# A change to a kernel

A Trainium2 kernel in raw Bass. Each change is traced through the code before it is run; then its result is given, and at the end why.

## The inputs

From the reference program:

~~~python
D_MODEL = 1024
BATCH = 1
SEQ = 1024
DEPTH = 2
HEAD_DIM = 32
SB_HEADS = 4
NSA_HEADS = 4
MOBA_HEADS = 4
Q_BLOCK = 128
SB_KTILE = 64
NSA_CMP_LEN = 32
NSA_CMP_STRIDE = 16
NSA_SEL_LEN = 64
NSA_TOP_N = 8
NSA_WINDOW = 512
MOBA_BLOCK = 256
MOBA_TOPK = 3
PEER_HEADS = 4
PEER_NKEYS = 128
PEER_N_EXPERTS = PEER_NKEYS * PEER_NKEYS
PEER_TOPK = 8
PEER_QDIM = 256
TOK_BLOCK = 128
N_BRANCHES = 3
SB_W = SB_HEADS * HEAD_DIM
NSA_W = NSA_HEADS * HEAD_DIM
MOBA_W = MOBA_HEADS * HEAD_DIM
IN_WIDTHS = (SB_W, SB_W, SB_W, NSA_W, HEAD_DIM, HEAD_DIM, HEAD_DIM, HEAD_DIM, HEAD_DIM, HEAD_DIM, 3 * NSA_HEADS, MOBA_W, HEAD_DIM, HEAD_DIM, N_BRANCHES * D_MODEL)
IN_WIDTH = sum(IN_WIDTHS)
DEEPNORM_ALPHA = (2.0 * DEPTH) ** 0.25
DEEPNORM_BETA = (8.0 * DEPTH) ** -0.25
LN_EPS = 1e-5
kernel_name = 'hybrid_sb_nsa_moba_peer_deepnorm'
_drawn_inputs = setup_inputs
def setup_inputs(seed: int = 0) -> dict:
    key = jax.random.key(seed)
    ks = jax.random.split(key, 20)
    L, D = DEPTH, D_MODEL
    nrm = lambda k, shape, s: s * jax.random.normal(k, shape, jnp.float32)
    return {
        'x': nrm(ks[0], (BATCH, SEQ, D), 1.0),
        'w_in': nrm(ks[1], (L, D, IN_WIDTH), D ** -0.5),
        'nsa_pe_k': nrm(ks[2], (L, NSA_CMP_LEN, HEAD_DIM), 0.02),
        'nsa_pe_v': nrm(ks[3], (L, NSA_CMP_LEN, HEAD_DIM), 0.02),
        'nsa_w_ck': nrm(ks[4], (L, NSA_CMP_LEN * HEAD_DIM, HEAD_DIM), (NSA_CMP_LEN * HEAD_DIM) ** -0.5),
        'nsa_w_cv': nrm(ks[5], (L, NSA_CMP_LEN * HEAD_DIM, HEAD_DIM), (NSA_CMP_LEN * HEAD_DIM) ** -0.5),
        'w_br_sb': nrm(ks[6], (L, SB_W, D), DEEPNORM_BETA * SB_W ** -0.5),
        'w_br_nsa': nrm(ks[7], (L, NSA_W, D), DEEPNORM_BETA * NSA_W ** -0.5),
        'w_br_moba': nrm(ks[8], (L, MOBA_W, D), DEEPNORM_BETA * MOBA_W ** -0.5),
        'w_out': nrm(ks[9], (L, D, D), DEEPNORM_BETA * D ** -0.5),
        'ln1_g': 1.0 + nrm(ks[10], (L, D), 0.01),
        'ln1_b': nrm(ks[11], (L, D), 0.01),
        'peer_wq': nrm(ks[12], (L, D, PEER_HEADS, PEER_QDIM), D ** -0.5),
        'peer_k1': nrm(ks[13], (L, PEER_HEADS, PEER_NKEYS, PEER_QDIM // 2), (PEER_QDIM // 2) ** -0.5),
        'peer_k2': nrm(ks[14], (L, PEER_HEADS, PEER_NKEYS, PEER_QDIM // 2), (PEER_QDIM // 2) ** -0.5),
        'peer_u': nrm(ks[15], (L, PEER_N_EXPERTS, D), D ** -0.5),
        'peer_v': nrm(ks[16], (L, PEER_N_EXPERTS, D), DEEPNORM_BETA * PEER_HEADS ** -0.5),
        'ln2_g': 1.0 + nrm(ks[17], (L, D), 0.01),
        'ln2_b': nrm(ks[18], (L, D), 0.01),
    }
def setup_inputs(seed=0):
    import zlib
    import numpy as np
    out = dict(_drawn_inputs(seed))
    spreads = {}
    factors = {'nsa_pe_k': 64.0, 'nsa_pe_v': 26.853, 'ln2_g': 9.409, 'ln2_b': 9.689}
    for name, (base, spread) in spreads.items():
        noise = np.random.default_rng([zlib.crc32(name.encode()), seed]).standard_normal(out[name].shape)
        drawn = base * np.exp(spread * noise) if base else spread * noise
        out[name] = __import__('jax').numpy.asarray(drawn.astype(out[name].dtype))
    for name, factor in factors.items():
        out[name] = (out[name] * factor).astype(out[name].dtype)
    return out
~~~

## The kernel

This version passes the check below. Parts that the changes do not touch are left out, as marked.

~~~python
from contextlib import ExitStack
import concourse.bass as bass
from concourse import mybir
F32 = mybir.dt.float32
BF16 = mybir.dt.bfloat16
I32 = mybir.dt.int32
U32 = mybir.dt.uint32
ALU = mybir.AluOpType
ACT = mybir.ActivationFunctionType
AX_X = mybir.AxisListType.X
P = 128
D = 1024
KC = D // P
SEQ = 1024
DEPTH = 2
HD = 32
NH = 4
CMP_STRIDE, CMP_LEN = 16, 32
NCMP = SEQ // CMP_STRIDE - 1
NSEL = SEQ // 64
NKEYS, TOPK, PH = 128, 8, 4
NEXP = PH * TOPK
N_EXPERTS = NKEYS * NKEYS
ALPHA = (2.0 * DEPTH) ** 0.25
LN_EPS = 1e-5
BIG = 1e30
FAR = 2.0 ** 100
NSA_SLOPES = [2.0 ** -(2 * h + 1) for h in range(NH)]
MOBA_SLOPES = [2.0 ** -(2 * h + 2) for h in range(NH)]
GT = 4
GW = GT * P
NG = DEPTH * SEQ // GW
TILES = SEQ // P
GATHER_SLOTS = 6
LATE_SLOTS = 9
ST = 2
NS = GT // ST
SECTIONS = [(g, s) for g in range(NG) for s in range(NS)]
SW = ST * P
ITEM = KC * 256
SLOT = 1024
RING = 4
GATES = 24
HALF_GATES = GATES // 2
PARTS = 4
CMP_W = KC * (2 * HD + 2)
PROJ = (2, 3, 4, 5, 1, 0)
PROJ_BANK = {2: 2, 3: 3, 4: 4, 5: 5, 1: 2, 0: 3}
C_ID, C_NTRI, C_NONE, C_PAST, C_BITS = 0, 128, 256, 384, 512
M_ID, M_NEG, M_KEEP, M_EDGE = 0, 128, 256, 384
C_W = 768
C_C = C_W + 768
C_F = C_C + 63
C_IOTA = C_F + 30
C_MH = C_IOTA + 8
C_END = C_MH + 4
C_KA = C_END
C_KC = C_KA + 2 * SEQ
C_ALL = C_KC + 64
R_POS, R_MOBA, R_BLOCK, R_SLC, R_WIN = 32, 33, 97, 113, 117
# ... lines 61 to 92 left out
UNITS = [(b, h) for h in range(NH) for b in ("win", "moba")] + [("slc", h) for h in range(NH)]
def row_chunks(u, i):
    if i < 4:
        return [(0, i + 1, 0)]
    if UNITS[u][0] == "win":
        return [(i - 4, 1, 0), (i - 3, 4, 128)]
    return [(0, i - 3, 0), (i - 3, 4, (i - 3) * P)]
def key_jobs(i):
    jobs = [[("moba", b), ("slc", b)] for b in range(i + 1)]
    near = [("win", b) for b in range(max(0, i - 4), i + 1)]
    return jobs + [near[n:n + 2] for n in range(0, len(near), 2)]
def row_steps(t, i):
    steps = [("zc", t, 0, 0.6)]
    for u in range(len(UNITS)):
        for c, (b0, nb, _) in enumerate(row_chunks(u, i)):
            steps.append(("score", t, (u, c), 0.25 + 0.15 * nb))
        if u == 1:
            steps.append(("weigh", t, 0, 0.0))
        if u == 4:
            steps.append(("turn_c", t, 0, 1.0))
        if u == 6 and i >= 4:
            steps.append(("chosen", t, 0, 0.3))
    return steps + [("log_sum", t, 0, 0.3), ("shift", t, 0, 0.3)]
def key_steps(t, i):
    jobs = key_jobs(i)
    steps = [("cmp", t, 0, 0.6)]
    for p, pair_ in enumerate(jobs):
        masked = sum(b == i or (br == "win" and b == i - 4) for br, b in pair_)
        steps.append(("keys", t, p, 0.9 * len(pair_) + 0.4 * masked))
        if p >= 1:
            steps.append(("values", t, p - 1, 1.8))
    return steps + [("values", t, len(jobs) - 1, 1.8)]
def stick_steps(t, i):
    steps = [("spread", t, 0, 0.0)] + [("stick", t, m, 0.9) for m in range(min(2, i + 1))] + [("soft", t, 0, 2.0)]
    for m in range(i + 1):
        steps.append(("suffix", t, m, 1.8))
        if m + 2 <= i:
            steps.append(("stick", t, m + 2, 0.9))
        if m >= 1:
            steps.append(("sticks", t, m - 1, 0.9))
    return steps + [("sticks", t, i, 0.9)]
def gate_steps(p):
    return [("gate", 0, (p, part), 1.72) for part in range(PARTS)]
def section_outs(s):
    out = [[("out", s, (k, part), 1.72) for part in range(PARTS)] for k in range(2 * ST)]
    return out[0] + out[1] + out[2] + [("mean", s, 0, 0.0)] + out[3][0:2] + [("norm", s, 0, 0.0)] + out[3][2:4] + [("mean", s, 1, 0.0)]
def query_steps(s, k):
    return [("query", s, (k, part), 1.72) for part in range(PARTS)]
def proj_steps(j):
    return [("proj", 0, (j, part), 1.72) for part in range(PARTS)]
def early_section():
    first = [("tanh", 0, 0, 0.0)] + [("gate", 0, (HALF_GATES, part), 0.0) for part in range(PARTS)]
    first += gate_steps(HALF_GATES + 1) + [("merge", 0, k, 1.5) for k in range(12)] + section_outs(0) + gate_steps(HALF_GATES + 2)
    second = [("norm", 0, 1, 0.0)] + gate_steps(HALF_GATES + 3)
    second += [("turn", 0, k, 1.5) for k in range(2 * ST)] + sum([query_steps(0, k) for k in range(4)], [])
    second += [("match", 0, k, 1.2) for k in range(2 * ST)] + [("route", 0, tt, 0.5) for tt in range(ST)]
    return first, second + sum([gate_steps(p) for p in range(HALF_GATES + 4, GATES)], [])
def head_steps(g):
    turns = [("hturn", 0, n, 1.5) for n in range(2 * GT)]
    proj = {j: proj_steps(j) for j in PROJ}
    vals = [("vals", 0, t, 3.3) for t in range(GT)]
    if g == 0:
        return turns + proj[2] + proj[3] + proj[4] + proj[5] + vals + proj[1] + proj[0]
    merge = [("merge", -1, k, 0.9) for k in range(12)]
    outs = section_outs(-1)
    norm = [("norm", -1, 1, 0.0)]
    turn = [("turn", -1, k, 1.5) for k in range(2 * ST)]
    query = [query_steps(-1, k) for k in range(4)]
    match = [("match", -1, k, 1.2) for k in range(2 * ST)]
    route = [("route", -1, tt, 0.5) for tt in range(ST)]
    steps = [("tanh", -1, 0, 0.0)]
    if g == NG:
        steps += merge + outs + turn[0:2] + norm + turn[2:4]
        return steps + sum(query, []) + match + route
    steps += turns[0:2]
    for n in range(6):
        steps += [merge[n], turns[2 + n]]
    steps += merge[6:8]
    for n in range(4):
        steps += [proj[2][n], merge[8 + n]]
    steps += proj[3][0:2] + outs + proj[3][2:4] + turn[0:2] + norm + proj[4] + turn[2:4] + proj[5]
    steps += sum(query, []) + vals[0:1] + match[0:2] + vals[1:2] + match[2:4] + vals[2:4] + route[0:1] + proj[1] + route[1:2] + proj[0]
    return steps
def steps_of(g):
    out = head_steps(g)
    if g == NG:
        return out
    half = g % 2
    share = [0, 5, 9, 12]
    for phase in range(GT + 1):
        streams = []
        if phase < 3:
            streams.append((0.0, sum([gate_steps(p) for p in range(share[phase], share[phase + 1])], []), 1.0))
        else:
            streams.append((0.0, early_section()[phase - 3], 0.95))
        if phase > 0:
            i = GT * half + phase - 1
            streams += [(0.0, key_steps(phase - 1, i), 1.0), (0.0, stick_steps(phase - 1, i), 1.0)]
        if phase == 0:
            streams += [(0.1, [("squeeze", 0, 0, 3.0)], 0.1), (.35, row_steps(phase, GT * half + phase), .65)]
        elif phase < GT:
            streams.append((0.0, row_steps(phase, GT * half + phase), 0.85))
        placed = []
        for n, (begin, steps, span) in enumerate(streams):
            whole, at = sum(st[3] for st in steps), 0.0
            for k, st in enumerate(steps):
                placed.append((begin + span * at / whole, n, k, st))
                at += st[3]
        out += [st for _, _, _, st in sorted(placed, key=lambda a: a[:3])]
# ... lines 202 to 204 left out
STEPS = [steps_of(g) for g in range(NG + 1)]
def ring_order():
    out = []
    for g in range(NG + 1):
        if g > 0:
            out += [("br", 2 * g - 1, b) for b in (2, 1, 0)] + [("o", 2 * g - 1, n) for n in range(4, 8)]
        if g < NG:
            out += [("v", g, h) for h in range(2)] + [("a0", g, h) for h in range(2)] + [("gate", g, n) for n in GATES_FIRST]
            out += [("br", 2 * g, b) for b in (2, 1, 0)] + [("o", 2 * g, n) for n in range(8)]
            out += [("gate", g, n) for n in GATES_NEXT] + [("q", 2 * g, n) for n in range(8)] + [("k", 2 * g)]
            out += [("gate", g, n) for n in GATES_LAST]
    return out
GATES_FIRST, GATES_NEXT, GATES_LAST = range(0, 28), range(28, 32), range(32, 2 * GATES)
RING_ORDER = ring_order()
RING_AT = {item: n for n, item in enumerate(RING_ORDER)}
HEAD_KINDS = ("hturn", "proj", "vals", "squeeze")
SECTION_KINDS = ("tanh", "merge", "out", "mean", "norm", "turn", "query", "match", "route")
ROW_KINDS = ("zc", "score", "turn_c", "chosen", "shift")
def row_numbers():
    use, read, order, reads = {}, {}, [], 0
    for g in range(NG):
        for kind, t, a, _ in STEPS[g]:
            if kind in ROW_KINDS:
                key = (kind, GT * g + t, a)
                use[key] = len(order)
                order.append(key)
                if kind != "turn_c":
                    reads += 1
                    read[key] = reads
    return use, read, order
ROW_USE, ROW_READ, ROW_ORDER = row_numbers()
def pairs_before(T):
    return sum(len(key_jobs(n % TILES)) for n in range(T))
def sb_before(T):
    i = T % TILES
    return (T // TILES) * (TILES * (TILES + 1) // 2) + i * (i + 1) // 2
BLOCKS = [(sec, table, ST * s + tt) for sec, (g, s) in enumerate(SECTIONS)
          for table, tt in (("u", 0), ("u", 1), ("v", 0), ("v", 1))]
SECTION_STEPS = 2 * ST * NEXP
ALL_STEPS = SECTION_STEPS * len(SECTIONS)
def cost(half, what):
    step, t, a, w = what
    i = GT * half + t
# ... lines 248 to 299 left out
EXPERT_US, EXPERT_AHEAD, TIGHT_AHEAD = 1.33, 3.0, -0.5
SPREAD, ROUTED, ROW_US = .8, [], 1.9
for _ in range(3):
    SHARES, ROUTED = expert_shares(ROUTED)
def row_slots():
    slots, uses, before, count, latest = [], [], [], {}, {}
# ... lines 306 to 317 left out
SUM_BLOCKS = [b for b, (sec, table, t) in enumerate(BLOCKS)
              if table == "v" and sec >= len(SECTIONS) - 2 and NEXP * (b + 1) > SHARES["rest"].start + 3]
EARLY_SUMS, DIAGS, ROUTING_ROWS = len(SUM_BLOCKS) - ST, 4, 10
def by_tensor(n):
    b, e = n // NEXP, n % NEXP
    if b in SUM_BLOCKS[:EARLY_SUMS]:
        return e < NEXP - 1 and (0 <= n - SHARES["rest"].start < ROUTING_ROWS or e % 3 == 2 and n > SHARES["rest"].start)
    return b in SUM_BLOCKS and e % 2 == 0
SUM_STEPS = [n for n in range(ALL_STEPS) if by_tensor(n)]
def rows_read_by(n):
    te = sum(m <= n for m in SUM_STEPS)
    return n + 1 - te, te
def sums_before(b):
    return sum(a < b for a in SUM_BLOCKS)
def first_and_last(b, tensor):
    own = [e for e in range(NEXP) if by_tensor(NEXP * b + e) == tensor]
    return own[0], own[-1]
WIDE_FROM = SHARES[(NG - 1, len(STEPS[NG - 1]) - 1)].stop + GATHER_SLOTS
ROW_SLOT, ROW_COUNT, ROW_BEFORE = row_slots()
def hybrid_layers(nc, consts, x_in, w_attn_a, w_attn_b, w_cmp, pe_cmp, w_merge, w_out, ln1, w_query,
                  keys, tab_u, tab_v, ln2, out):
    x_mid = nc.dram_tensor("x_mid", [SEQ, D], F32, kind="Internal").ap()
    ctx = ExitStack()
    with ctx:
        def sb(name, shape, dt=F32):
            return ctx.enter_context(nc.sbuf_tensor(name, shape, dt))
        def sem(name):
            return ctx.enter_context(nc.semaphore(name))
# ... lines 346 to 350 left out
        G = sb("G", [P, 3, NS, KC * SW])
        oT = sb("oT", [P, 3, GW])
        QA = sb("QA", [P, GT, NH * P])
        KA = sb("KA", [P, 2, SEQ])
        KN = sb("KN", [P, 64])
# ... lines 356 to 363 left out
        ln2_gb = sb("ln2_gb", [P, 2, D])
# ... lines 365 to 397 left out
        PT = [scratch[:, 0, 2048 + 1024 * b:2048 + 1024 * (b + 1)] for b in range(2)]
# ... lines 399 to 410 left out
        ps = ctx.enter_context(nc.psum_tensor("ps", [P, 8, 512], F32))
        def bank(b):
            return ps[:, b, :]
        def pair(b):
            return ps[:, b:b + 2, :].rearrange("p a n -> p (a n)")
        def v_half(t):
            return ps[:, t // 2, 256 * (t % 2):256 * (t % 2) + 236]
        def head_row(t):
            return G[:, 1 + t // 2, 0, D * (t % 2):D * (t % 2 + 1)]
        def turned(b, c, t, n=1):
            f = G[:, b, t // ST, SW * c:SW * (c + n)].rearrange("p (c n) -> p c n", c=n)
            return f[:, :, P * (t % ST):P * (t % ST + 1)]
        def row_of(b, t):
            return G[:, b, t // ST, D * (t % ST):D * (t % ST + 1)]
# ... lines 425 to 428 left out
        def row_slot(n):
            k = ROW_SLOT[n]
            return rows[:, k, :] if k < GATHER_SLOTS else late_rows[k - GATHER_SLOTS]
        def diag(j):
            return scratch[:, 1, P * (j % DIAGS):P * (j % DIAGS + 1)]
        def summed(b, hf):
            return bank(2 * (sums_before(b) % 2) + hf)
# ... lines 436 to 460 left out
        def section_columns(sec):
            return slice(SW * SECTIONS[sec][1], SW * (SECTIONS[sec][1] + 1))
        def piece(sec, kind, k):
            if SECTIONS[sec][1] > 0:
                return bank(6 + k % 2)
            return bank(6 if kind in ("merge", "out") else k % 2)
        def depth(sec, kind):
            return 1 if SECTIONS[sec][1] == 0 and kind in ("merge", "out") else 2
        def gate_bank(p):
            return bank(1 if p > HALF_GATES + 3 and p % 2 == 0 else 6)
        early, later = scratch[:, 0, 0:ITEM], scratch[:, 0, ITEM:2 * ITEM]
        last = scratch[:, 1, 2 * SEQ:4096]
        def wide(flat):
            return flat.rearrange("p (c n) -> p c n", c=KC)
        def home(item):
            if item in RING_AT:
                n = RING_AT[item]
                return wring[:, n % RING, :], item_landed[n % RING], 16 * (n // RING + 1)
            name = item[0] if len(item) == 2 else f"{item[0]}{item[2]}"
            if name == "a1":
                return wide(early), side_landed[name], 16 * (item[1] + 1)
            if name == "b":
                return wide(last[:, 0:KC * 160]), side_landed[name], 16 * (item[1] + 1)
            view = {"oh0": G[:, 0, 0, :], "oh1": later, "qh0": G[:, 1, 0, :], "qh1": G[:, 2, 0, :],
                    "qh2": G[:, 0, 0, :], "qh3": later, "k": early[:, 0:KC * P]}[name]
            return view, side_landed[name], 16 * (item[1] // NS + 1)
        def quarter(flat, width):
            return flat[:, 0:4 * width].rearrange("p (c n) -> p c n", c=4)
        def ln1_gb(sec):
            return G[:, 2, SECTIONS[sec][1], :].rearrange("p (b n) -> p b n", b=2)
        block = ctx.enter_context(nc.Block())
        @block.sync
        def _(sp):
            def used(item):
                kind, n = item[0], item[1]
                if kind == "a1":
                    sp.wait_ge(proj_done, 6 * n + 2)
                elif kind == "a0":
                    sp.wait_ge(proj_done, 6 * n + 6)
                elif kind == "v":
                    sp.wait_ge(v_done, GT * (n + 1))
                elif kind == "br":
                    sp.wait_ge(merge_done, 12 * n + 4 * (2 - item[2]) + 4)
                elif kind == "k":
                    sp.wait_ge(scores_done, 2 * ST * (n + 1))
                elif kind == "oh":
                    sp.wait_ge(out_done, 2 * ST * n + ST)
                else:
                    m, part = item[2] // PARTS, item[2] % PARTS
                    parts_done, done, twos = {"gate": (gate_part, gate_done, GATES // 2), "o": (out_part, out_done, 2),
                                              "q": (query_part, query_done, 2)}[kind]
                    if part < PARTS - 1:
                        sp.wait_ge(parts_done, (PARTS - 1) * (twos * n + m) + part + 1)
                    else:
                        sp.wait_ge(done, 2 * (twos * n + m) + 2)
            def chunks(w, lo, hi, width, h=None):
                c = slice(0, KC) if h is None else slice(KC // 2 * h, KC // 2 * (h + 1))
                return w[:, 0:KC * width].rearrange("p (c n) -> p c n", c=KC)[:, c, lo:hi]
            def load(*item):
                if item in RING_AT and RING_AT[item] >= RING:
                    used(RING_ORDER[RING_AT[item] - RING])
                view, landed, _ = home(item)
                kind, n = item[0], item[1]
                layer = n // 2 if kind in ("a1", "a0", "b", "v", "gate") else n // 4
                if kind == "a1":
                    src = chunks(w_attn_a[layer], 256, 512, 512)
                elif kind == "b":
                    src = chunks(w_attn_b[layer], 0, 160, 396)
                elif kind == "a0":
                    view, src = quarter(view, 256), chunks(w_attn_a[layer], 0, 256, 512, item[2])
                elif kind == "v":
                    view, src = quarter(view, 236), chunks(w_attn_b[layer], 160, 396, 396, item[2])
                elif kind == "br":
                    view = view.rearrange("p (f n) -> p f n", f=2)
                    src = w_merge[layer, item[2]:item[2] + 4:3, :, KC * 512:].rearrange("f p n -> p f n")
                elif kind == "k":
                    src = keys[layer]
                elif kind == "gate":
                    m, part = item[2] // PARTS % 6, item[2] % PARTS
                    src = w_merge[layer, 3 * (m % 2) + m // 2][:, SLOT * part:SLOT * (part + 1)]
                elif kind in ("oh", "qh"):
                    q = item[2]
                    src = (w_out if kind == "oh" else w_query)[layer, q // 2][:, ITEM * (q % 2):ITEM * (q % 2 + 1)]
                else:
                    m, part = item[2] // PARTS, item[2] % PARTS
                    src = (w_out if kind == "o" else w_query)[layer, m][:, SLOT * part:SLOT * (part + 1)]
                sp.dma_start(view, src).then_inc(landed, 16)
            def x_src(T):
                return (x_in if T < TILES else x_mid)[(T % TILES) * P:(T % TILES + 1) * P, :]
            def head_rows(g, t):
                T = GT * g + t
                if T >= TILES:
                    sp.wait_ge(y_stored[t], 16 * ((T - TILES) // GT + 1))
                sp.dma_start(head_row(t), x_src(T)).then_inc(row_landed[t], 16)
            def residual(sec):
                g, s_ = SECTIONS[sec]
                sp.wait_ge(x1T_free, sec + 1)
                for t in range(ST * s_, ST * (s_ + 1)):
                    sp.dma_start(row_of(1, t), x_src(GT * g + t)).then_inc(resid_landed[t], 16)
            def norm_rows(sec):
                layer = SECTIONS[sec][0] // 2
                sp.wait_ge(mixed, 2 * (sec + 1))
                sp.dma_start(ln1_gb(sec), ln1[layer].partition_broadcast(P)).then_inc(ln1_landed, 16)
            def late_section(sec):
                g = SECTIONS[sec][0]
                load("oh", sec, 1)
                residual(sec)
                if g + 1 < NG:
                    load("b", g + 1)
                    sp.dma_start(last[:, KC * 160:KC * 160 + CMP_W], w_attn_b[(g + 1) // 2, :, KC * 396:]).then_inc(cmp_landed, 16)
                for n in range(4, 8):
                    load("o", sec, n)
                norm_rows(sec)
                if g + 1 < NG:
                    sp.wait_ge(x_turned, 8 * (g + 1) + 8)
                load("qh", sec, 0)
                load("qh", sec, 1)
# ... lines 578 to 585 left out
            for g in range(NG):
                layer = g // 2
                if g > 0:
                    sp.wait_ge(oT_copied, GT * g)
                load("a1", g)
                if g > 0:
                    late_section(NS * g - 1)
                else:
                    load("b", g)
                    sp.dma_start(last[:, KC * 160:KC * 160 + CMP_W], w_attn_b[layer, :, KC * 396:]).then_inc(cmp_landed, 16)
                for h in range(2):
                    load("v", g, h)
                for h in range(2):
                    load("a0", g, h)
                if g == 0:
                    sp.dma_start(ln2_gb[:, :, :], ln2[layer].partition_broadcast(P)).then_inc(ln2_landed, 16)
                sec = NS * g
                for n in GATES_FIRST:
                    load("gate", g, n)
                for b in (2, 1, 0):
                    load("br", sec, b)
                residual(sec)
                for n in range(4):
# ... lines 609 to 617 left out
                for n in GATES_LAST:
# ... lines 619 to 624 left out
                    if n == 2 * GATES - 4:
                        sp.wait_ge(idx_ready, GT * g + ST)
                        load("oh", sec + 1, 0)
                    load("gate", g, n)
                if g + 1 < NG:
                    head_rows(g + 1, 2)
                    head_rows(g + 1, 3)
                if g == NG // DEPTH:
                    sp.wait_ge(y_ready, TILES)
                    sp.dma_start(ln2_gb[:, :, :], ln2[layer].partition_broadcast(P)).then_inc(ln2_landed, 16)
                for b in (2, 1, 0):
                    load("br", sec + 1, b)
            sp.wait_ge(oT_copied, GT * NG)
            late_section(NS * NG - 1)
        @block.gpsimd
        def _(pool):
            for b, (sec, table, t) in enumerate(BLOCKS):
# ... lines 642 to 644 left out
                for e in range(NEXP):
                    n = NEXP * b + e
                    if n == WIDE_FROM:
                        pool.wait_ge(oT_copied, GT * NG)
                    if by_tensor(ROW_BEFORE[n]):
                        pool.wait_ge(rows_summed, rows_read_by(ROW_BEFORE[n])[1])
# ... lines 651 to 657 left out
        def _(pe):
            pe.wait_ge(ident_landed, 16)
            def arrived(*item):
                view, landed, count = home(item)
                pe.wait_ge(landed, count)
                return view
            def held(*item):
                return home(item)[0]
            def weight(kind, sec, m, part, first):
                if SECTIONS[sec][1] > 0 and (kind == "q" or m == 0):
                    w = (arrived if first and part % 2 == 0 else held)(kind + "h", sec, 2 * m + part // 2)
                    return w[:, SLOT * (part % 2):SLOT * (part % 2 + 1)]
                return (arrived if first else held)(kind, sec, PARTS * m + part)
            def turn(dst, src):
                return pe.matmul(dst, src, ident[0:src.shape[0], 0:src.shape[0]], is_transpose=True,
                                 start=True, stop=True)
            def section(sec, kind, a):
# ... lines 675 to 677 left out
                if kind == "merge":
                    hf, b = a % 4 // 2, 2 - a // 4
                    if a == 0:
                        pe.wait_ge(oT_copied, GT * g + ST * (s_ + 1))
                        pe.wait_ge(gate_copied, GATES * g + (HALF_GATES + 2 if s_ == 0 else GATES))
                    if a >= deep:
                        pe.wait_ge(merged, 12 * sec + a - deep + 1)
                    w = (arrived if a % 4 == 0 else held)("br", sec, b)
                    for n in range(2):
# ... lines 687 to 689 left out
                    mm.then_inc(merge_done, 1)
                elif kind == "out":
                    k, part = a
                    t, m = ST * s_ + k % ST, k // ST
                    if part == 0:
                        if k == 0:
                            pe.wait_ge(mixed, 2 * (sec + 1))
                        if k >= deep:
                            pe.wait_ge(out_added, 2 * ST * sec + k - deep + 1)
                    w = weight("o", sec, m, part, k % ST == 0)
                    for n in range(2):
                        c = 2 * part + n
                        mm = pe.matmul(piece(sec, kind, k), turned(0, c, t)[:, 0, :], w[:, 512 * n:512 * (n + 1)],
                                       start=(c == 0), stop=(c == KC - 1))
                    if part < 3 and k % ST == ST - 1:
                        mm.then_inc(out_part, 1)
                    if part == 3:
                        mm.then_inc(out_done, 1)
                elif kind == "turn":
# ... lines 709 to 711 left out
                    if a == 0 and s_ == 0:
                        pe.wait_ge(rows_read, ROW_READ[("shift", GT * g + GT - 1, 0)])
                    if a == 1 and s_ > 0:
                        pe.wait_ge(out_added, 2 * ST * (sec + 1))
                    if a >= deep:
                        pe.wait_ge(x1T_copied, 2 * ST * sec + a - deep + 1)
                    for c in range(4):
                        kc = 4 * (a % 2) + c
                        mm = turn(piece(sec, kind, a)[:, P * c:P * (c + 1)], x1[:, t, P * kc:P * (kc + 1)])
                    mm.then_inc(x1_turned, 1)
                elif kind == "query":
                    k, part = a
                    if part == 0:
                        if k == 0:
                            pe.wait_ge(x1T_copied, 2 * ST * (sec + 1))
                        if k >= deep:
                            pe.wait_ge(query_copied, 4 * sec + k - deep + 1)
                    w = weight("q", sec, k // 2, part, k % 2 == 0)
                    for c in range(2):
# ... lines 731 to 739 left out
                elif kind == "match":
# ... lines 741 to 743 left out
                    if a >= deep:
                        pe.wait_ge(scores_copied, 2 * ST * sec + a - deep + 1)
                    w = (arrived if a == 0 else held)("k", sec)
                    for c in range(4):
# ... lines 748 to 751 left out
            def head(g, kind, a):
                half = g % 2
                if kind == "hturn":
# ... lines 755 to 759 left out
                    elif a == 0 and g > 0:
                        pe.wait_ge(oT_copied, GT * g)
                        pe.wait_ge(gate_copied, GATES * g)
                    for c in range(4):
                        mm = turn(bank(a % 4)[:, P * c:P * (c + 1)], head_row(t)[:, P * (4 * hf + c):P * (4 * hf + c + 1)])
# ... lines 765 to 818 left out
            for g in range(NG + 1):
                half = g % 2
                def row_bank(kind, T, a):
                    use = ROW_USE[(kind, T, a)]
                    if use >= 2:
                        before = ROW_ORDER[use - 2]
                        if before[0] == "turn_c":
                            pe.wait_ge(pc_copied, before[1] + 1)
                        else:
                            pe.wait_ge(rows_read, ROW_READ[before])
                    return bank(use % 2)
                for kind, t, a, _ in STEPS[g]:
                    T = GT * g + t
# ... lines 832 to 835 left out
                    elif kind == "gate":
                        p, part = a
                        k = GATES * g + p
                        if part == 0:
                            if p == 0:
                                pe.wait_ge(scores_copied, 2 * GT * g)
                            elif p == HALF_GATES + 2:
                                pe.wait_ge(out_added, 2 * ST * (NS * g + 1))
                            elif p == HALF_GATES + 4:
                                pe.wait_ge(scores_copied, 2 * ST * (NS * g + 1))
                            else:
                                pe.wait_ge(gate_copied, k - (p > HALF_GATES + 4))
                        w = (arrived if p % 2 == 0 else held)("gate", g, PARTS * (p // 2) + part)
                        for c in range(2):
                            for n in range(2):
# ... lines 851 to 891 left out
                    elif kind == "chosen":
                        pe.wait_ge(chosen_ready, 4 * (T // TILES) + i - 3)
                        z = row_bank(kind, T, a)
                        turn(z[:, 0:P], aug[:, :]).then_inc(rows_done, 1)
# ... lines 896 to 907 left out
                    elif kind == "keys":
                        jobs = key_jobs(i)[a]
                        N = pairs_before(T) + a
                        pe.wait_ge(rows_read, ROW_READ[("shift", T, 0)])
                        if N >= 1:
                            pe.wait_ge(weights_ready, N)
# ... lines 914 to 927 left out
                    elif kind == "values":
                        jobs = key_jobs(i)
                        N = pairs_before(T) + a
# ... lines 931 to 938 left out
                    elif kind == "stick":
                        M = sb_before(T) + a
# ... lines 941 to 948 left out
                    elif kind == "suffix":
                        M = sb_before(T) + a
# ... lines 951 to 965 left out
                    elif kind == "sticks":
                        M = sb_before(T) + a
# ... lines 968 to 987 left out
        def _(act):
            chain = [0]
            def after(ins):
                chain[0] += 1
                ins.then_inc(act_chain, 1)
                act.wait_ge(act_chain, chain[0])
# ... lines 994 to 1001 left out
            def expert_finish(b):
                sec, table, t = BLOCKS[b]
                T = GT * SECTIONS[sec][0] + t
                if table == "u":
                    act.wait_ge(gelu_in, T + 1)
                    nc.scalar.activation(gel[:, :], gel[:, :], ACT.Exp).then_inc(gelu_exp, 1)
                else:
                    act.wait_ge(var2_ready, T + 1)
                    after(nc.scalar.activation(mv2[:, 3:4], mv2[:, 2:3], ACT.Ln))
                    nc.scalar.activation(mv2[:, 4:5], mv2[:, 3:4], ACT.Exp, scale=-0.5).then_inc(rstd2, 1)
            def store(b):
                sec, table, t = BLOCKS[b]
                T = GT * SECTIONS[sec][0] + t
                if table == "v":
                    act.wait_ge(y_ready, T + 1)
                    dst = (x_mid if T < TILES else out)[(T % TILES) * P:(T % TILES + 1) * P, :]
                    act.dma_start(dst, x1[:, t, :]).then_inc(y_stored[t], 16)
# ... lines 1019 to 1036 left out
            def experts(g, n):
                for at in SHARES[(g, n)]:
                    expert_step(at)
            def expert_gates(sec):
                g, s_ = SECTIONS[sec]
                act.wait_ge(topk_ready, GT * g + ST * (s_ + 1))
                act_top = top[:, ST * s_:ST * (s_ + 1), :, :]
                nc.scalar.activation(act_top, act_top, ACT.Exp).then_inc(top_exp, 1)
            def section(sec, kind, a):
                g, s_ = SECTIONS[sec]
                toks = section_columns(sec)
                if kind == "tanh":
                    nc.scalar.preload_act_table_set("exp_and_others")
                    act.wait_ge(gate_copied, GATES * g + (HALF_GATES if s_ == 0 else GATES))
                    for b in (2, 1, 0):
                        raw = G[:, b, s_, :]
                        nc.scalar.activation(raw, raw, ACT.Tanh, scale=0.5).then_inc(gate_sig, 1)
                    nc.scalar.preload_act_table_set("natural_log_exp_and_others")
                elif kind == "mean":
                    T = GT * g + ST * s_ + a
                    act.wait_ge(var_ready, T + 1)
                    after(nc.scalar.activation(mv[:, a, 3:4], mv[:, a, 2:3], ACT.Ln))
                    nc.scalar.activation(mv[:, a, 4:5], mv[:, a, 3:4], ACT.Exp, scale=-0.5).then_inc(rstd, 1)
                elif kind == "turn":
                    t, hf = ST * s_ + a // 2, a % 2
# ... lines 1062 to 1064 left out
                elif kind == "query" and a[1] == 3:
                    k = a[0]
                    act.wait_ge(query_done, 4 * sec + k + 1)
                    nc.scalar.copy(G[:, 2, s_, 2 * SW * k:2 * SW * (k + 1)], piece(sec, kind, k)).then_inc(query_copied, 1)
                elif kind == "match":
                    t, hf = ST * s_ + a // 2, a % 2
# ... lines 1071 to 1130 left out
            for g in range(NG + 1):
                half = g % 2
                for n, (kind, t, a, _) in enumerate(STEPS[g]):
                    T = GT * g + t
# ... lines 1135 to 1138 left out
                    elif kind == "gate":
                        p, part = a
                        if part == PARTS - 1:
                            act.wait_ge(gate_done, GATES * g + p + 1)
                            if p == HALF_GATES:
                                act.wait_ge(idx_ready, GT * g)
                            b, kc = p % HALF_GATES // 4, 2 * (p % 4)
                            nc.scalar.copy(G[:, b, p // HALF_GATES, SW * kc:SW * (kc + 2)], gate_bank(p)).then_inc(gate_copied, 1)
                    elif kind == "zc":
                        act.wait_ge(rows_read, ROW_READ[(kind, T, a)])
# ... lines 1149 to 1174 left out
                    elif kind == "keys":
                        N = pairs_before(T) + a
                        w = 512 * len(key_jobs(i)[a])
                        act.wait_ge(keys_done, N + 1)
                        if N >= 2:
                            act.wait_ge(values_done, N - 1)
                        nc.scalar.activation(PT[N % 2][:, 0:w], pair(2)[:, 0:w], ACT.Exp, scale=-1.0).then_inc(weights_ready, 1)
                    elif kind == "spread":
                        for h in range(NH):
# ... lines 1184 to 1186 left out
                    elif kind == "stick":
                        M = sb_before(T) + a
# ... lines 1189 to 1195 left out
                    elif kind == "suffix":
                        M = sb_before(T) + a
# ... lines 1198 to 1212 left out
            for t in range(GT):
                act.wait_ge(y_stored[t], 16 * NG)
        @block.vector
        def _(dve):
            v = nc.vector
            chain = [0]
            def after(ins):
                chain[0] += 1
                ins.then_inc(dve_chain, 1)
                dve.wait_ge(dve_chain, chain[0])
# ... lines 1223 to 1233 left out
            def norm_begin(row, st, m_, ready, gb, eps):
                for h in range(2):
                    ins = v.bn_stats(st[:, h, :], row[:, 512 * h:512 * (h + 1)])
                after(ins)
                after(v.bn_aggr(m_[:, 0:2], st[:, :, :]))
                v.tensor_scalar(m_[:, 2:3], m_[:, 1:2], eps, None, ALU.add).then_inc(ready, 1)
                r3 = row.rearrange("p (c n) -> p c n", c=gb.shape[1])
                return v.scalar_tensor_tensor(out=r3, in0=r3, scalar=m_[:, 0:1], in1=gb, op0=ALU.subtract, op1=ALU.mult)
            def norm_end(row, m_, done, n, gb):
                dve.wait_ge(done, n)
                after(v.scalar_tensor_tensor(out=m_[:, 5:6], in0=m_[:, 4:5], scalar=m_[:, 4:5], in1=m_[:, 2:3],
                                             op0=ALU.mult, op1=ALU.mult))
                after(v.tensor_scalar(m_[:, 5:6], m_[:, 5:6], -0.5, 1.5, ALU.mult, ALU.add))
                after(v.tensor_tensor(m_[:, 6:7], m_[:, 5:6], m_[:, 4:5], ALU.mult))
                r3 = row.rearrange("p (c n) -> p c n", c=gb.shape[1])
                return v.scalar_tensor_tensor(out=r3, in0=r3, scalar=m_[:, 6:7], in1=gb, op0=ALU.mult, op1=ALU.add)
            def gelu_finish(g, t):
                T = GT * g + t
                dve.wait_ge(gelu_exp, T + 1)
                after(v.tensor_scalar(gel[:, :], gel[:, :], 1.0, None, ALU.add))
                after(v.reciprocal(gel[:, :], gel[:, :]))
                after(v.tensor_tensor(wts[:, t, :], dots[:, t, :], gel[:, :], ALU.mult))
                ins = v.tensor_tensor(wts[:, t, :], wts[:, t, :], gw[:, GT * (g % 2) + t, :], ALU.mult)
                if g == NG - 1 and t >= GT - len(SUM_BLOCKS):
                    ins.then_inc(weights_set, 1)
                else:
                    after(ins)
            def expert_finish(b):
                sec, table, t = BLOCKS[b]
                g = SECTIONS[sec][0]
                if table == "u":
                    gelu_finish(g, t)
                else:
                    norm_end(x1[:, t, :], mv2, rstd2, GT * g + t + 1, ln2_gb[:, 1:2, :]).then_inc(y_ready, 1)
            def expert_step(n):
                b, e = n // NEXP, n % NEXP
# ... lines 1270 to 1289 left out
                else:
# ... lines 1291 to 1297 left out
                    if e == NEXP - 1:
                        dve.wait_ge(row_used, rows_read_by(n)[0])
                        if b in SUM_BLOCKS:
# ... lines 1301 to 1305 left out
                            dve.wait_ge(sums_added, sums_before(b) + 1)
                        dve.wait_ge(ln2_landed, 16 * (g // 2 + 1))
                        after(norm_begin(y, stats2, mv2, var2_ready, ln2_gb[:, 0:1, :], LN_EPS / ALPHA ** 2))
                if n == ALL_STEPS - 1:
                    expert_finish(b)
            def experts(g, n):
                for at in SHARES[(g, n)]:
                    expert_step(at)
            def weigh_compressed(T):
                t, i = T % GT, T % TILES
                nct = 8 * i + 7
                dve.wait_ge(zc_exp, T + 1)
                after(v.tensor_scalar(rden[:, 0:NH], den[:, 12:16], 1e-30, None, ALU.max))
                after(v.reciprocal(rden[:, 0:NH], rden[:, 0:NH]))
                dve.wait_ge(gates_ready, T // GT + 1)
                after(v.tensor_tensor(rden[:, NH:2 * NH], rden[:, 0:NH], gates[:, t, :], ALU.mult))
                if T >= 1:
                    dve.wait_ge(pc_copied, T)
                v.tensor_tensor(zcn[:, :, 0:nct], zc[:, :, 0:nct], rden[:, NH:2 * NH].unsqueeze(2).to_broadcast([P, NH, nct]),
                                ALU.mult).then_inc(zcn_ready, 1)
# ... lines 1326 to 1336 left out
                def tap(o):
                    return pg[:, o:o + 4 * (NSEL - 1) + 1:4]
# ... lines 1339 to 1347 left out
            def spread_rows(use, t, lo):
                return v.tensor_tensor(QA[lo:lo + 32, t, :].rearrange("p (h q) -> p h q", h=NH),
                                       bank(use % 2)[lo:lo + 32, 0:P].unsqueeze(1).to_broadcast([32, NH, P]),
                                       cst[lo:lo + 32, C_MH:C_MH + NH].unsqueeze(2).to_broadcast([32, NH, P]), ALU.mult)
# ... lines 1352 to 1394 left out
            def expert_gates(sec):
                g, s_ = SECTIONS[sec]
                t0 = ST * s_
                dve.wait_ge(top_exp, sec + 1)
                rows_ = top[:, t0:t0 + ST, :, :].rearrange("p t h k -> p (t h) k")
                sums = topsum[:, PH * t0:PH * (t0 + ST)]
                after(v.tensor_reduce(sums, rows_, AX_X, ALU.add))
                after(v.reciprocal(sums, sums))
                after(v.tensor_scalar(sums, sums, 1.0 / ALPHA, None, ALU.mult))
                n = GT * (g % 2) + t0
                after(v.tensor_tensor(gw[:, n:n + ST, :].rearrange("p t (h k) -> p (t h) k", h=PH), rows_,
                                      sums.unsqueeze(2).to_broadcast([P, ST * PH, TOPK]), ALU.mult))
            def section(sec, kind, a):
                g, s_ = SECTIONS[sec]
                toks = section_columns(sec)
                if kind == "merge":
                    k, bi, pc = 12 * sec + a, a // 4, a % 4
                    b, kc = 2 - bi, 2 * pc
                    dve.wait_ge(gate_sig, 3 * sec + bi + 1)
                    dve.wait_ge(merge_done, k + 1)
                    eb = G[:, b, s_, SW * kc:SW * (kc + 2)]
                    v.scalar_tensor_tensor(out=eb, in0=eb, scalar=1.0, in1=piece(sec, kind, a),
                                           op0=ALU.add, op1=ALU.mult).then_inc(merged, 1)
                    if bi > 0 and a % 2 == 1:
                        dve.wait_ge(merged, k + 1)
                        dst, add = (G[:, n, s_, SW * (kc - 2):SW * (kc + 2)] for n in ((2, 1) if bi == 1 else (0, 2)))
                        ins = v.tensor_tensor(dst, dst, add, ALU.add)
                        if bi == 2:
                            ins.then_inc(mixed, 1)
                        else:
                            after(ins)
# ... lines 1426 to 1450 left out
            for g in range(NG + 1):
                half = g % 2
                def soft_rows(T, m):
                    M = sb_before(T) + m
# ... lines 1455 to 1474 left out
                for n, (kind, t, a, _) in enumerate(STEPS[g]):
                    T = GT * g + t
# ... lines 1477 to 1545 left out
def kernel(**inputs):
# ... lines 1547 to 1550 left out
    L = DEPTH
    def slices(w):
        n = w.shape[2]
        return np.ascontiguousarray(w.reshape(L, KC, P, n).transpose(0, 2, 1, 3)).reshape(L, P, KC * n)
# ... lines 1555 to 1561 left out
    merge = []
# ... lines 1563 to 1584 left out
    t = {k: nc.dram_tensor(f"in_{k}", val.shape, F32, kind="ExternalInput").ap() for k, val in arrays.items()}
    o = nc.dram_tensor("out_rows", (SEQ, D), F32, kind="ExternalOutput").ap()
# ... lines 1587 to 1591 left out
~~~

## The check

Each version is built for the chip and then run in the instruction-level simulator with its race detector on. The run must end, and the outputs must be finite and agree with the reference within bounds. A version can fail by a data race, a semaphore race, a deadlock, NaN or inf, wrong values, a read of memory that it has not written, or a refusal by the build. The simulator fills memory that was never written with NaN and refuses most reads of bytes that still belong to an earlier tile. The race detector takes semaphore waits and drains, with what follows from them, as order. Queue order serves between TensorE's matmuls and transposes, except in the row-tile case below; on another engine it does not order a compute instruction's write after an earlier compute instruction's read, whatever the distance. It also counts as data races, when nothing orders them, two engines on one PSUM bank and 32-partition quadrant, reads included; two matmuls from different row tiles of one tiling mode into one bank and quadrant; and two Pool instructions in which different Q7 cores both read or both write the same 16 partitions, the cores being counted from each operand's start partition. A wait on an engine's compute instruction covers its earlier compute instructions. Most reads of SBUF or PSUM bytes last written under another tensor's name are refused, padding included.

## Change 1, to the kernel above

~~~diff
--- before.py
+++ after.py
@@ -112,7 +112,7 @@
             steps.append(("turn_c", t, 0, 1.0))
         if u == 6 and i >= 4:
             steps.append(("chosen", t, 0, 0.3))
-    return steps + [("log_sum", t, 0, 0.3), ("shift", t, 0, 0.3)]
+    return steps + [("log_sum", t, 0, 0.3)]
 def key_steps(t, i):
     jobs = key_jobs(i)
     steps = [("cmp", t, 0, 0.6)]
@@ -141,7 +141,7 @@
 def proj_steps(j):
     return [("proj", 0, (j, part), 1.72) for part in range(PARTS)]
 def early_section():
-    first = [("tanh", 0, 0, 0.0)] + [("gate", 0, (HALF_GATES, part), 0.0) for part in range(PARTS)]
+    first = [("tanh", 0, b, 0.0) for b in (2, 1, 0)] + [("gate", 0, (HALF_GATES, part), 0.0) for part in range(PARTS)]
     first += gate_steps(HALF_GATES + 1) + [("merge", 0, k, 1.5) for k in range(12)] + section_outs(0) + gate_steps(HALF_GATES + 2)
     second = [("norm", 0, 1, 0.0)] + gate_steps(HALF_GATES + 3)
     second += [("turn", 0, k, 1.5) for k in range(2 * ST)] + sum([query_steps(0, k) for k in range(4)], [])
@@ -160,13 +160,16 @@
     query = [query_steps(-1, k) for k in range(4)]
     match = [("match", -1, k, 1.2) for k in range(2 * ST)]
     route = [("route", -1, tt, 0.5) for tt in range(ST)]
-    steps = [("tanh", -1, 0, 0.0)]
+    tanh = [("tanh", -1, b, 0.0) for b in (2, 1, 0)]
+    steps = tanh[0:1]
     if g == NG:
+        steps += tanh[1:3]
         steps += merge + outs + turn[0:2] + norm + turn[2:4]
         return steps + sum(query, []) + match + route
-    steps += turns[0:2]
-    for n in range(6):
-        steps += [merge[n], turns[2 + n]]
+    steps += turns[0:2] + tanh[1:2] + turns[2:3] + merge[0:1] + turns[3:4] + tanh[2:3]
+    for n in range(2, 6):
+        steps += [merge[n - 1], turns[2 + n]]
+    steps += merge[5:6]
     steps += merge[6:8]
     for n in range(4):
         steps += [proj[2][n], merge[8 + n]]
@@ -189,9 +192,11 @@
             i = GT * half + phase - 1
             streams += [(0.0, key_steps(phase - 1, i), 1.0), (0.0, stick_steps(phase - 1, i), 1.0)]
         if phase == 0:
-            streams += [(0.1, [("squeeze", 0, 0, 3.0)], 0.1), (.35, row_steps(phase, GT * half + phase), .65)]
+            streams += [(-0.01, [("squeeze", 0, 0, 3.0)], 0.0), (.33, row_steps(phase, GT * half + phase), .58)]
         elif phase < GT:
-            streams.append((0.0, row_steps(phase, GT * half + phase), 0.85))
+            streams.append((0.0, row_steps(phase, GT * half + phase), 0.82))
+        if phase < GT:
+            streams.append((0.985 if phase == 0 else 0.93, [("shift", phase, 0, 0.3)], 0.0))
         placed = []
         for n, (begin, steps, span) in enumerate(streams):
             whole, at = sum(st[3] for st in steps), 0.0
@@ -467,7 +472,7 @@
         def depth(sec, kind):
             return 1 if SECTIONS[sec][1] == 0 and kind in ("merge", "out") else 2
         def gate_bank(p):
-            return bank(1 if p > HALF_GATES + 3 and p % 2 == 0 else 6)
+            return bank(1 if p > HALF_GATES + 3 and p % 2 == 1 else 6)
         early, later = scratch[:, 0, 0:ITEM], scratch[:, 0, ITEM:2 * ITEM]
         last = scratch[:, 1, 2 * SEQ:4096]
         def wide(flat):
@@ -599,6 +604,9 @@
                     load("a0", g, h)
                 if g == 0:
                     sp.dma_start(ln2_gb[:, :, :], ln2[layer].partition_broadcast(P)).then_inc(ln2_landed, 16)
+                elif g == NG // DEPTH + 1:
+                    sp.wait_ge(y_ready, TILES)
+                    sp.dma_start(ln2_gb[:, :, :], ln2[layer].partition_broadcast(P)).then_inc(ln2_landed, 16)
                 sec = NS * g
                 for n in GATES_FIRST:
                     load("gate", g, n)
@@ -629,9 +637,6 @@
                 if g + 1 < NG:
                     head_rows(g + 1, 2)
                     head_rows(g + 1, 3)
-                if g == NG // DEPTH:
-                    sp.wait_ge(y_ready, TILES)
-                    sp.dma_start(ln2_gb[:, :, :], ln2[layer].partition_broadcast(P)).then_inc(ln2_landed, 16)
                 for b in (2, 1, 0):
                     load("br", sec + 1, b)
             sp.wait_ge(oT_copied, GT * NG)
@@ -693,9 +698,11 @@
                     t, m = ST * s_ + k % ST, k // ST
                     if part == 0:
                         if k == 0:
-                            pe.wait_ge(mixed, 2 * (sec + 1))
+                            pe.wait_ge(mixed, 2 * sec + 1)
                         if k >= deep:
                             pe.wait_ge(out_added, 2 * ST * sec + k - deep + 1)
+                    if part == 2 and k == 0:
+                        pe.wait_ge(mixed, 2 * (sec + 1))
                     w = weight("o", sec, m, part, k % ST == 0)
                     for n in range(2):
                         c = 2 * part + n
@@ -841,7 +848,7 @@
                                 pe.wait_ge(scores_copied, 2 * GT * g)
                             elif p == HALF_GATES + 2:
                                 pe.wait_ge(out_added, 2 * ST * (NS * g + 1))
-                            elif p == HALF_GATES + 4:
+                            elif p == HALF_GATES + 5:
                                 pe.wait_ge(scores_copied, 2 * ST * (NS * g + 1))
                             else:
                                 pe.wait_ge(gate_copied, k - (p > HALF_GATES + 4))
@@ -1046,12 +1053,13 @@
                 g, s_ = SECTIONS[sec]
                 toks = section_columns(sec)
                 if kind == "tanh":
-                    nc.scalar.preload_act_table_set("exp_and_others")
-                    act.wait_ge(gate_copied, GATES * g + (HALF_GATES if s_ == 0 else GATES))
-                    for b in (2, 1, 0):
-                        raw = G[:, b, s_, :]
-                        nc.scalar.activation(raw, raw, ACT.Tanh, scale=0.5).then_inc(gate_sig, 1)
-                    nc.scalar.preload_act_table_set("natural_log_exp_and_others")
+                    if a == 2:
+                        nc.scalar.preload_act_table_set("exp_and_others")
+                        act.wait_ge(gate_copied, GATES * g + (HALF_GATES if s_ == 0 else GATES))
+                    raw = G[:, a, s_, :]
+                    nc.scalar.activation(raw, raw, ACT.Tanh, scale=0.5).then_inc(gate_sig, 1)
+                    if a == 0:
+                        nc.scalar.preload_act_table_set("natural_log_exp_and_others")
                 elif kind == "mean":
                     T = GT * g + ST * s_ + a
                     act.wait_ge(var_ready, T + 1)
~~~

### Trace

1. Hunks in diff order.
 - `row_steps` drops `shift`. It returns as its own stream in phases 0 to 3 (it touches `ROW_ORDER`, `rows_read`, banks 0/1).
 - `early_section` and `head_steps` split `tanh` into three steps, b = 2, 1, 0 (G, `gate_sig`, ACT tables). The head interleaves them with `hturn` and `merge`.
 - Stream starts and spans change for `squeeze` and the row steps.
 - `gate_bank` swaps parity for p > 15 (banks 1 and 6), and the `scores_copied` wait moves from p = 16 to p = 17.
 - The second `ln2_gb` load moves from the end of g = 2 into g = 3, after `a0`.
 - `out` k = 0 waits `mixed` at `2 * sec + 1` for part 0, and at the full `2 * (sec + 1)` only at part 2 (G[:,0], bank 6).
 - ACT's `tanh` body does one b per step.

2. Shift. Could a `shift` precede its `log_sum`? In phase 0 the row steps begin at .33 and span .58, so they all start before .91; `shift` sits at .985. In phases 1 to 3 the rows start before .82 and `shift` is at .93. `row_numbers` reads `STEPS`, so `ROW_USE`, `ROW_READ` and the bank parity follow the new order on every engine alike. `turn` a = 0 of section 0 waits `ROW_READ[("shift", GT * g + GT - 1, 0)]`; that shift is in phase 3 and the turn in phase 4, so the wait looks backwards. `squeeze` sorts first at -0.01. Its body and waits are left out, so nothing is claimed about it.

3. Tanh order. For a = 2 ACT waits `gate_copied`; b = 1 and b = 0 come later on the same engine, behind that same wait, which covered every copy of the section. Their `gate_sig` increments still come in the order 2, 1, 0, matching DVE's `3 * sec + bi + 1`. In `head_steps` b = 1 comes after two turns and b = 0 after turn 3. `merge[4]`, the first with bi = 1, comes later, and so does `merge[8]`. The merge list is 0, 1 to 4, 5, 6, 7, then 8 to 11; the turns are 0, 1, 2, 3, then 4 to 7. None is lost or repeated. A printed `expert_finish` could issue `Ln` between the split tanhs while the exp set is active; the Trainium skill's page "ScalarE: Activation LUTs" says a back-end pass normally puts a load before every activation that needs one. That costs time only.

4. Gate banks. Old: p = 16, 18, 20, 22 on bank 1. New: 17, 19, 21, 23 on bank 1; 16, 18, 20, 22 on bank 6.
 - p = 16 on bank 6: last user is gate 15. The else branch waits `gate_copied` ≥ k - 0 = 24g + 16, so gates 0 to 15 are copied out.
 - p = 17 on bank 1: last user is `match` a = 3. It waits `scores_copied` ≥ 4(2g + 1), all four scores of the section.
 - p = 18: waits 24g + 17, so gate 16 has left bank 6. p = 19 waits 24g + 18, so gate 17 has left bank 1. p = 23 waits 24g + 22, so gate 21 is out.
 - Afterwards `hturn` a = 0 waits `GATES * g` and section-1 `merge` waits `GATES`.
 Gate 16 copies into G[:,1,1], not into the query target G[:,2,0]. The swap holds.

5. ln2 load. Could the later load stall the DVE for ever? NG = 4 and NG // DEPTH = 2, so it now issues at g = 3, after `y_ready` ≥ 8, with `layer` = 1. The DVE's consumers for g = 2 wait `ln2_landed` ≥ 32. Whether T = 8 reaches that wait before the head of g = 3 has freed the ring slots ahead of this load depends on `SHARES`, built in left-out lines. Section 4's first v block ends after 96 expert steps that start late in g = 2, which points to well into g = 3; it stays open but unlikely.

6. The `mixed` split, data side. `mixed` increments at bi = 2, odd a: a = 9 (kc = 2, columns 0 to 4·SW) and a = 11 (kc = 6, columns 4·SW to 8·SW). `out` part 0 reads c = 0, 1, part 1 reads c = 2, 3, part 2 reads c = 4, 5. So `2 * sec + 1` covers parts 0 and 1, and the new wait at part 2 covers the rest. G is sound.

7. The `mixed` split, bank side. Did the old wait also guard PSUM? `out` k = 0 writes `piece(sec, "out", 0)`: bank 6 in both section types. It has `k >= deep` false, so no `out_added` wait. Who last reads bank 6?
 - s_ = 1, deep 2: merge a goes to bank 6 + a % 2, so a = 10 is on bank 6 and a = 11 on bank 7. PE issues merge 11 after `merged` ≥ 12·sec + 10, meaning merges 0 to 9 have been read. DVE's read for a = 10, `in1=piece(sec, kind, a)`, comes after a = 9's add, which is what gives `mixed` = 2·sec + 1.
 - Take sec 7 at g = NG: steps run `merge + outs` with nothing between. PE: merge 10 writes bank 6, merge 11 waits `merged` ≥ 94 and writes bank 7, then `out` k = 0 part 0 waits `mixed` ≥ 15, met by a = 9's add. It then writes bank 6 with `start=(c == 0)`. DVE's read of merge 10 (it makes `merged` 95) is ordered by neither wait.
 - s_ = 0, deep 1: all merges use bank 6. PE merge 11 waits `merged` ≥ 12·sec + 11, covering reads 0 to 10. DVE's read of merge 11 is then unordered against `out` k = 0.
 Formerly `mixed` ≥ 2(sec + 1) came after a = 11's add, which itself waits `merged` ≥ k + 1, so every read was finished.

8. Does something else close it? `weight` for s_ = 1, m = 0 waits for `oh` half 0, loaded after `idx_ready` long before these merges; half 1, behind `residual`, is needed only at part 2. For s_ = 0 the "o" load comes behind `x1T_free`, whose increment is left out, so that case might be closed. The odd-section case is not closed in any printed line; lines 675–677 open `section` unseen. The skill's page "PSUM — Partial Sum Buffer" says the hardware does not arbitrate a TensorE write against a VectorE read of one bank and quadrant, and that it gives wrong data or a collision error. Here it is a write after an unordered read of the same bytes as well.

9. Weighing. The step 7 overlap exists in every odd section whatever the timing, since no semaphore path runs from DVE's merge-10 read to PE's first `out` matmul. The ln2 stall is only possible. Wrong values could follow from the overwrite, but the race detector meets the access pair first. The forecast is a data race on PSUM bank 6 between `out` k = 0 and the DVE's last merge read.

Verdict before the run: it fails with a data race (chance of passing: 5 in 100).

### Result

The version failed with a data race.

~~~text
PsumBankConflict: PSUM bank conflict (core 0): DVE READ(ps) and the earlier PE WRITE(ps) both use PSUM bank 6, partitions 0-31, and nothing orders them: the earlier instruction is PE instruction #575 and engine DVE is only synchronized with PE instructions through #572.
Prior Instruction I-5677 :  PE Matmult out=[dt.float32@ps_set+3072:[[4096, 128], [1, 512]]] in=[dt.float32@wring_set+3584:[[4096, 128], [1, 512]], dt.float32@G_set+256:[[12288, 128], [1, 128]]] start_tensor_calc=False stop_tensor_calc=False tile_size=(128, 128) tile_position=(0, 0) 
Current Instruction I-15433 : DVE TensorScalarPtr wait:S[merge_done]>=12 out=[dt.float32@G_set+1536:[[12288, 128], [1, 512]]] in=[dt.float32@G_set+1536:[[12288, 128], [1, 512]], 1, dt.float32@ps_set+3072:[[4096, 128], [1, 512]]] op0=AluOpType.add reverse0=False op1=AluOpType.mult reverse1=False apply_transpose=False is_tensor_scalar_addr=False is_scalar_tensor_tensor=True is_tensor_tensor_scan=False negate_second_output=False  update:S[merged]++1
  Fi
~~~

## Trying a fix

Step 7 found this, in its `s_ = 0` case. `ps_set+3072` is bank 6; `S[merge_done]>=12` with `G_set+1536` is section 0's merge 11 in DVE; PE #575 reads `G_set+256`, so c = 1 of `out` k = 0, past the #572 that DVE's wait covers.

~~~diff
--- before.py
+++ after.py
@@ -700,4 +700,5 @@
                         if k == 0:
                             pe.wait_ge(mixed, 2 * sec + 1)
+                            pe.wait_ge(merged, 12 * sec + 12 - deep + 1)
                         if k >= deep:
                             pe.wait_ge(out_added, 2 * ST * sec + k - deep + 1)
~~~

The new wait asks for `merged` 12·sec + 12 where `deep` is 1 and 12·sec + 11 where it is 2, so the last DVE read of bank 6 precedes `out` k = 0. In odd sections k = 1 takes bank 7 after the full `mixed` wait. DVE makes both counts without any `out`, so no cycle arises. The early `squeeze`, later `shift` and later `ln2_gb` load rest on left-out lines and could still fail, which leaves moderate risk. Chance of passing: 76 in 100.

The patched version passed the check.

The run confirms the cause and the count for `deep` = 1; odd sections were not tested alone, and the patched version was not run on a chip. The patch cures the fault. It gives up part of the early start: `out` k = 0 no longer overlaps DVE's last read of bank 6, but may still start before a = 11's add, so the `mixed` split remains.

## Why change 1 failed

One PSUM bank and quadrant may not be used by two engines without order between them; the check states this, and so does the Trainium skill's page "PSUM — Partial Sum Buffer". Before the change the full `mixed` count, `2 * (sec + 1)`, came from a = 11's add, which itself waits `merged` ≥ k + 1, so it implied every merge read. By that page a chip does not arbitrate: a collision error, or lost merge sums, could follow (not run).

The trace in hindsight. Step 7 decided it: it saw that the old `mixed` wait also guarded bank 6, and its `s_ = 0` bullet is exactly the reported pair. One clause of step 8 is false: `late_section` issues `load("oh", sec, 1)` ahead of `residual(sec)`, so half 1 is not "behind `residual`". That half is needed only at part 2 either way, so the conclusion stands. Step 9's "no semaphore path" claims more than step 8's "not closed in any printed line", since parts of the PE and DVE code are left out. The counts hold on recount: 94, 95 and 15 for section 7, and 24g + 16 to 24g + 22 for the gates.

Step 8 rested on left-out lines in holding that the even-section case "might be closed" through `x1T_free`; the result shows that in section 0 it is not. The odd-section race was not reported by any run, though the printed lines leave it open and the patch covers it.

Step 5's possible ln2 stall and step 2's unseen `squeeze` move are both in the patched version too, and that version passed.

To carry over. When a wait for finished data is lowered to start a matmul sooner, list the accesses by other engines that the old count also ordered before it. Then check that some remaining order covers each one that conflicts with the matmul, in PSUM by bank and 32-partition quadrant.
